# A change to a kernel

A Trainium2 kernel in raw Bass. Each change is traced through the code before it is run; then its result is given, and at the end why.

## The inputs

From the reference program:

~~~python
D_MODEL = 1024
BATCH = 1
SEQ = 256
DEPTH = 2
DEC_BATCH = 8
DEC_SEQ = 1
PAST_LEN = 2048
PAGE_SIZE = 128
N_LAYERS_A = (DEPTH + 1) // 2
N_LAYERS_B = DEPTH // 2
DN_HEADS = 8
DN_DK = 128
DN_DV = 128
DN_QK_W = DN_HEADS * DN_DK
DN_V_W = DN_HEADS * DN_DV
CONV_WIDTH = 4
CONV_CH = 2 * DN_QK_W + DN_V_W
CHUNK = 64
POOL_WINDOWS = (2, 4, 8, 16)
POOL_GROUPS = len(POOL_WINDOWS)
POOL_W = D_MODEL
POOL_GW = POOL_W // POOL_GROUPS
POOL_BUF = max(POOL_WINDOWS) - 1
N_MEM = 256
X_HEADS = 4
X_DH = 128
X_W = X_HEADS * X_DH
D_FF = 2816
N_EXPERTS = 8
TOP_K = 2
D_FF_EXPERT = 3584
A_IN_W = CONV_CH + DN_V_W + 2 * DN_HEADS + X_W
A_MIX_W = DN_V_W + X_W
B_IN_W = POOL_W + X_W
B_MIX_W = POOL_W + X_W
EPS = 1e-6
kernel_name = "hybrid_deltanet_pool_memxattn_decode_step"
_drawn_inputs = setup_inputs
def setup_inputs(seed: int = 0) -> dict:
    key = jax.random.key(seed)
    ks = iter(jax.random.split(key, 40))
    def nrm(shape, scale):
        return jax.random.normal(next(ks), shape, jnp.float32) * scale
    def gain(shape):
        return 1.0 + nrm(shape, 0.1)
    na, nb = N_LAYERS_A, N_LAYERS_B
    return {
        'x_prompt': nrm((BATCH, SEQ, D_MODEL), 1.0),
        'x_sample': nrm((DEC_BATCH, DEC_SEQ, D_MODEL), 1.0),
        'state_dn': nrm((na, DEC_BATCH, DN_HEADS, DN_DK, DN_DV), 0.1),
        'state_dn_conv': nrm((na, DEC_BATCH, CONV_WIDTH - 1, CONV_CH), 1.0),
        'state_pool': nrm((nb, DEC_BATCH, POOL_BUF, POOL_W), 1.0),
        'cache_mem_k': nrm((DEPTH, DEC_BATCH, N_MEM, X_HEADS, X_DH), 1.0),
        'cache_mem_v': nrm((DEPTH, DEC_BATCH, N_MEM, X_HEADS, X_DH), 1.0),
        'mem_prompt': nrm((BATCH, N_MEM, D_MODEL), 1.0),
        'a_norm1': gain((na, D_MODEL)),
        'a_w_in': nrm((na, D_MODEL, A_IN_W), D_MODEL ** -0.5),
        'a_conv_w': nrm((na, CONV_WIDTH, CONV_CH), CONV_WIDTH ** -0.5),
        'a_a_log': jnp.log(jax.random.uniform(next(ks), (na, DN_HEADS), jnp.float32, 1.0, 16.0)),
        'a_dt_bias': -4.0 + nrm((na, DN_HEADS), 0.5),
        'a_o_norm': gain((na, DN_DV)),
        'a_w_out': nrm((na, A_MIX_W, D_MODEL), A_MIX_W ** -0.5),
        'a_norm2': gain((na, D_MODEL)),
        'a_ffn_wi': nrm((na, D_MODEL, 2 * D_FF), D_MODEL ** -0.5),
        'a_ffn_wo': nrm((na, D_FF, D_MODEL), D_FF ** -0.5),
        'b_norm1': gain((nb, D_MODEL)),
        'b_w_in': nrm((nb, D_MODEL, B_IN_W), D_MODEL ** -0.5),
        'b_pool_w': nrm((nb, POOL_GROUPS, POOL_GW, POOL_GW), POOL_GW ** -0.5),
        'b_pool_scale': gain((nb, POOL_W)),
        'b_w_out': nrm((nb, B_MIX_W, D_MODEL), B_MIX_W ** -0.5),
        'b_norm2': gain((nb, D_MODEL)),
        'b_router': nrm((nb, D_MODEL, N_EXPERTS), D_MODEL ** -0.5),
        'b_moe_wi': nrm((nb, N_EXPERTS, D_MODEL, 2 * D_FF_EXPERT), D_MODEL ** -0.5),
        'b_moe_wo': nrm((nb, N_EXPERTS, D_FF_EXPERT, D_MODEL), D_FF_EXPERT ** -0.5),
        'm_norm': gain((DEPTH, D_MODEL)),
        'm_w_k': nrm((DEPTH, D_MODEL, X_W), D_MODEL ** -0.5),
        'm_w_v': nrm((DEPTH, D_MODEL, X_W), D_MODEL ** -0.5),
        'final_norm': gain((D_MODEL,)),
    }
def setup_inputs(seed=0):
    import zlib
    import numpy as np
    out = dict(_drawn_inputs(seed))
    spreads = {}
    factors = {}
    for name, (base, spread) in spreads.items():
        noise = np.random.default_rng([zlib.crc32(name.encode()), seed]).standard_normal(out[name].shape)
        drawn = base * np.exp(spread * noise) if base else spread * noise
        out[name] = __import__('jax').numpy.asarray(drawn.astype(out[name].dtype))
    for name, factor in factors.items():
        out[name] = (out[name] * factor).astype(out[name].dtype)
    return out
~~~

## The kernel

This version passes the check below. Parts that the changes do not touch are left out, as marked.

~~~python
from contextlib import ExitStack
import numpy as np
import concourse.bass as bass
from concourse import mybir
F32 = mybir.dt.float32
F32R = mybir.dt.float32r
I32 = mybir.dt.int32
ALU = mybir.AluOpType
ACT = mybir.ActivationFunctionType
AX = mybir.AxisListType.X
P = 128
D = 1024
KD = D // P
SEQ, NS = 256, 8
T = SEQ + NS
H = 8
NCH = SEQ // P
CW = 4
CT = 24
PRE = CW - 1 + SEQ + CW * NS
ACTW = PRE - (CW - 1)
S0 = SEQ + CW - 1
XH = 4
NM = 256
MT = NM // P
BH = NS * XH
DBH = NS * H
# ... lines 28 to 31 left out
KE = FE // P
SG, SL = 3, 32
C = SG * SL
ROUNDS = -(-T // C)
PW = 15
PCOL = PW + SEQ + (PW + 1) * NS
EPS = 1e-6
DCH = 2048
DRAW = 2
DSET = 2
ARENA = DRAW * DCH + DSET * 2 * DCH
WREG = 28672
FQ = FE // 8
# ... lines 45 to 53 left out
LOADS = [3] * RDOWN + [2] * (RUP - RDOWN)
GATHER_BANK = [4, 6, 7]
# ... lines 56 to 61 stand in the diff
POOL_ORDER = [6, 7, 4, 5, 2, 3, 0, 1]
# ... lines 63 to 76 left out
HALVED = [n for n, (kind, _) in enumerate(DENSE) if SPLIT[kind]]
TURN = {n: q for q, n in enumerate(HALVED)}
# ... lines 79 to 85 stand in the diff
CINV = CTIE + E * E
CN = CINV + 4 * 16
# ... lines 88 to 93 left out
def build(nc, ins, outs):
    ctx = ExitStack()
    with ctx:
# ... lines 97 to 100 left out
        consts = sb("consts", CN)
# ... lines 102 to 109 left out
        ubuf = sb("ubuf", KD * T)
# ... lines 111 to 114 left out
        ring = at("ring", 0, WREG, F32)
# ... lines 116 to 118 left out
        PP = [ctx.enter_context(nc.psum_tensor(f"PP{i}", [P, 1024], F32)) for i in range(4)]
        def bank(b):
            return PP[b // 2][:, (b % 2) * 512:(b % 2) * 512 + 512]
        ident = consts[:, CIDENT:CIDENT + P]
        tri = consts[:, CTRI:CTRI + P]
# ... lines 124 to 130 stand in the diff
        u = ubuf[:, :].rearrange("p (k t) -> p k t", k=KD)
        def cut(buf, at, n):
            return buf[:, at:at + n]
        arena = ARENA
# ... lines 135 to 138 left out
        state = ring[:, DRAW * DCH:DRAW * DCH + DBH * P]
# ... lines 140 to 145 left out
        hidl = at("hidl", arena + FT * T, FT * T, F32R)
        uh = [None, at("uh1", arena + 2 * FT * T, KD * T, F32R)]
        ul = [None, at("ul1", arena + 2 * FT * T + KD * T, KD * T, F32R)]
        assert 2 * FT * T + 2 * KD * T <= WREG - ARENA
# ... lines 150 to 156 stand in the diff
        T64 = [cut(ring, arena + 5280 + 512 * c, 512).rearrange("p (x j) -> p x j", j=64) for c in range(2)]
# ... lines 158 to 162 left out
        gen = gat_("gen", 0, GEN)
# ... lines 164 to 171 left out
        cat = cut(gen, 1056, 12 * T).rearrange("p (m c) -> p m c", m=12)
# ... lines 173 to 175 left out
        SC = 8968
# ... lines 177 to 199 left out
        kq_diag = cut(gen, 4224, 2 * DBH * 16)
        TU = [cut(gen, SC + 512 * c, 512) for c in range(2)]
        Ub = [cut(gen, SC + 1024, 1024), cut(ubuf, 0, 1024)]
        vtok = [cut(gen, SC + 2048, 1024), cut(ring, 2048, 1024)]
# ... lines 204 to 210 stand in the diff
        DS = SC + 4096
        kq = cut(gen, DS, 128).rearrange("p (n c) -> p n c", c=2)
        v64 = cut(gen, DS + 128, 64)
        kqd = cut(gen, DS + 192, 64)
# ... lines 215 to 220 left out
        kpad, upad = (cut(ring, arena + 6400 + 128 * i, 128) for i in range(2))
        assert 4096 + 1744 <= 5840 and 6400 + 256 <= CT * PRE
        urow = cut(gen, DS + 576, 128)
# ... lines 224 to 249 left out
        spread = cut(gen, 8000, 3 * 2 * P)
# ... lines 251 to 276 left out
        cG, cnG, cdl, ceG, ctail, ceGl, lnb = (cut(small, 328 + 16 * i, 16) for i in range(7))
# ... lines 278 to 290 left out
        def s(name):
            if name not in names:
                names[name] = sem(name)
            return names[name]
# ... lines 295 to 329 left out
        def quad(b):
            return slice(32 * b, 32 * b + 32)
        def heads32(b):
            return b.rearrange("p (x j) -> p x j", j=32)
        def heads128(b):
            return b.rearrange("p (x j) -> p x j", j=P)
# ... lines 336 to 455 left out
        def _(pool):
# ... lines 457 to 478 left out
            pool.wait_ge(s("conv_state"), 2)
            store(outs["conv"], convio)
            def faded(k):
                for g in groups(k):
                    for q in range(4):
                        n = 16 * (k // 2) + 4 * q + g
# ... lines 485 to 493 stand in the diff
            pool.wait_ge(s("sd_cat"), 1)
# ... lines 495 to 512 stand in the diff
            pool.wait_ge(s("S_done"), 2)
            pool.dma_start(outs["S"], Sb).then_inc(s("kv_S_stored"), 16)
            pool.wait_ge(s("kv_S_stored"), 80)
            pool.memset(diag_b, 0.0).then_inc(s("diag_zero"), 1)
# ... lines 517 to 552 left out
        def _(a):
            own = [0]
            def link(ins_):
                own[0] += 1
                ins_.then_inc(s("act_own"), 1)
                a.wait_ge(s("act_own"), own[0])
# ... lines 559 to 650 left out
            def a_evict(t):
# ... lines 652 to 655 left out
                elif t < AZ:
# ... lines 657 to 660 left out
                    a.activation(smp[:, t - AQ, :, CW - 1], src[:, SEQ:T], ACT.Copy).then_inc(s("ain_out"), 1)
# ... lines 662 to 665 left out
            def decays(c):
                a.wait_ge(s("dl_neg"), c + 1)
# ... lines 668 to 673 stand in the diff
                    a.activation(vtok[0], PP[1][:, :], ACT.Copy).then_inc(s("dl_vt"), 1)
                    a.wait_ge(s("coef_dif"), 1)
                    for dst, src in ((ceG, cG), (ctail, cdl), (ceGl, cgt[:, 0:16]), (sgb[:, 0:64], sgt[:, 0:64])):
                        a.activation(dst, src, ACT.Exp).then_inc(s("coef_exp"), 1)
# ... lines 678 to 684 stand in the diff
                if t == 3:
                    a.wait_ge(s("diag_zero"), 1)
# ... lines 687 to 713 left out
                    a.activation(sqq[(t - 9) % 8], act[:, t - 9, :], ACT.Square).then_inc(s("l2_sq"), 1)
# ... lines 715 to 724 stand in the diff
                for g in groups(k):
                    for q in range(4):
# ... lines 727 to 762 stand in the diff
                    a.activation(half(wrow[c], g), bank(4 - 2 * c + g), ACT.Copy).then_inc(s("dl_u"), 1)
            cat_h = cath[0].rearrange("p (k t) -> p k t", t=T)
            parts = (slice(0, P), slice(P, T))
            def squares(c):
                sqv = sq.rearrange("p (k t) -> p k t", t=T)
                a.activation(sqv[:, :, parts[c]], cat[:, 0:H, parts[c]], ACT.Square).then_inc(s("on_sq"), 1)
            def head_root(c):
                a.wait_ge(s("on_mm"), 2 * c + 1)
# ... lines 771 to 785 stand in the diff
            a.wait_ge(s("on_done"), 1)
            a.activation(cat_h[:, 0:H, parts[0]], cat[:, 0:H, parts[0]], ACT.Copy).then_inc(s("m_hi"), 1)
            a.wait_ge(s("state_stored0"), 32)
            dense_high(a, AT["a_out", 0])
            a.wait_ge(s("dl_o"), 2)
            a.activation(cat[:, 0:H, SEQ - P:SEQ], PP[2][:, :].rearrange("p (m c) -> p m c", m=H), ACT.Copy).then_inc(s("dl_cat"), 1)
# ... lines 792 to 824 left out
            def pool_high(n):
                for q in range(2 * n, 2 * n + 2):
                    m = POOL_ORDER[q]
                    a.wait_ge(s("pm_mm"), q + 1)
                    a.activation(cat_hb[:, m, :], bank(POOL_BANK[q])[:, 0:T], ACT.Copy, scale=gains[:, GPS + m:GPS + m + 1])\
# ... lines 830 to 836 stand in the diff
            next_high(AT["b_in", 2])
# ... lines 838 to 907 left out
        def _(v):
            own = [0]
            def link(ins_):
                own[0] += 1
                ins_.then_inc(s("dve_own"), 1)
                v.wait_ge(s("dve_own"), own[0])
# ... lines 914 to 1102 left out
            v.tensor_copy(cio[:, :, 0:3], pre[:, :, SEQ:SEQ + 3]).then_inc(s("conv_state"), 1)
# ... lines 1104 to 1110 left out
            def cols64(m0):
                return act[:, m0:m0 + H, S0:S0 + CW * (NS - 1) + 1:CW].rearrange("p x b -> p b x")
            def as_bx(b):
                return b.rearrange("p (b x) -> p b x", x=H)
            def by_group(b):
# ... lines 1116 to 1137 stand in the diff
                    .then_inc(s("dl_neg"), 1)
            def key_triangle(c):
                v.wait_ge(s("dl_dt"), H * (c + 1))
                v.wait_ge(s("dl_kk"), c + 1)
                v.tensor_tensor(MTb[c], PP[2 - c][:, :], DT[c], ALU.mult).then_inc(s("dl_mt"), 1)
            def triangle(c):
                v.wait_ge(s("dl_mt"), c + 1)
# ... lines 1145 to 1151 stand in the diff
                upper = TU[c][:, HALF:2 * HALF]
                link(v.tensor_tensor(heads32(upper), heads32(bank(4 - 2 * c)[:, 0:HALF]), pair32.unsqueeze(1).to_broadcast([P, H, 32]),
# ... lines 1154 to 1163 stand in the diff
                lower, upper = TU[c][:, 0:HALF], TU[c][:, HALF:2 * HALF]
# ... lines 1165 to 1172 stand in the diff
            def pair_blocks(c):
                v.wait_ge(s("dl_z"), 2 * LV + c + 1)
                for b in (2, 0):
                    ins_ = v.tensor_scalar(heads128(Ub[c])[quad(b), :, quad(b + 1)], heads32(bank(4 - 2 * c)[quad(b), HALF:2 * HALF]),
                                           -1.0, None, ALU.mult)
                ins_.then_inc(s("dl_un"), 1)
# ... lines 1179 to 1182 left out
            def state_sum(k):
                for i, g in enumerate(groups(k)):
                    v.wait_ge(s("sd_outer"), 2 * k + i + 1)
                    if k < FADES:
                        v.wait_ge(s("faded"), 2 * k + i + 1)
                    else:
                        v.wait_ge(s("faded_late"), 2 * (k - FADES) + i + 1)
                    v.tensor_tensor(state_part(k, g), state_part(k, g), heads128(bank(6 + i)), ALU.add).then_inc(s("state_new"), 1)
            def sample_rows():
                v.wait_ge(s("sd_mm"), 2)
                rk = bank(7)[:, 2 * P:3 * P].rearrange("p (g i c) -> p i g c", g=4, c=2)
                egs, bs = sgb[:, 0:64], sgb[:, 64:128]
                v.wait_ge(s("sd_rows"), 1)
                link(v.tensor_tensor(by_group(t64), rk[:, :, :, 0], by_group(egs), ALU.mult))
                link(v.tensor_tensor(u64, v64, t64, ALU.subtract))
                link(v.tensor_tensor(u64, u64, bs, ALU.mult))
                v.tensor_copy(padded(upad), by_group(u64))
                v.tensor_tensor(by_group(qku), rk[:, :, :, 1], by_group(egs), ALU.mult).then_inc(s("sd_u"), 1)
                v.wait_ge(s("sd_u"), 1)
                link(v.tensor_tensor(t64, bank(7)[:, 0:64], u64, ALU.mult))
                v.tensor_tensor(cat[:, 0:H, SEQ:T].rearrange("p x b -> p b x"), as_bx(t64), as_bx(qku), ALU.add)\
                    .then_inc(s("sd_cat"), 1)
            v.wait_ge(s("conv_state"), 2)
            decay_mask(0)
            v.wait_ge(s("dl_tok"), 2)
            v.tensor_copy(vtok[1], PP[1][:, :]).then_inc(s("dl_vt"), 1)
# ... lines 1209 to 1249 stand in the diff
            def gated(c):
                v.wait_ge(s("on_sq"), c + 1)
                link(v.scalar_tensor_tensor(out=cat[:, 0:H, parts[c]], in0=z[:, :, parts[c]], scalar=gains[:, GON:GON + 1],
                                            in1=cat[:, 0:H, parts[c]], op0=ALU.mult, op1=ALU.mult))
            def head_inverse(c):
                v.wait_ge(s("head_rt"), c + 2)
                v.reciprocal(rs[:, parts[c]], rt[:, parts[c]]).then_inc(s("head_inv"), 1)
            def cat_low(k0, k1, cols):
# ... lines 1258 to 1260 left out
                v.tensor_tensor(lo[:, k0:k1, cols], cat[:, k0:k1, cols], hi[:, k0:k1, cols].bitcast(F32), ALU.subtract)\
# ... lines 1262 to 1268 stand in the diff
            v.wait_ge(s("on_mm"), 2)
            v.tensor_tensor(cat[:, 0:H, parts[0]], cat[:, 0:H, parts[0]], heads(PP[0][:, :]), ALU.mult).then_inc(s("on_done"), 1)
            cat_low(0, H, parts[0])
# ... lines 1272 to 1611 left out
        def _(t_):
# ... lines 1613 to 1731 left out
                tile(bank(A_BANK[t])[:, 0:T], w, (t % 2) * P, (uh[0], ul[0]), T, square).then_inc(s("ain_mm"), 1)
# ... lines 1733 to 1807 left out
            def cols(c):
                return slice(c * P, (c + 1) * P)
            def head(x):
                return slice(x * P, (x + 1) * P)
            def grow(c, out):
# ... lines 1813 to 1822 stand in the diff
                mm.then_inc(s("dl_tok"), 1)
            def blocks32(out, left, right):
                for x in range(H):
                    for b in range(4):
                        mm = pe.matmul(out[quad(b), quad(x)], left(x, b), right(x, b), start=True, stop=True)
                return mm
            def key_block(c):
                return lambda x, b: MTb[c][quad(b), x * P + 32 * b:x * P + 32 * b + 32]
            def block_of(buf, at_=0):
                return lambda x, b: buf[quad(b), at_ + 32 * x:at_ + 32 * x + 32]
            def own(x, b):
                return ident[quad(b), quad(b)]
# ... lines 1835 to 1846 stand in the diff
                    for b in (0, 2):
                        mm = pe.matmul(bank(5 - 2 * c)[quad(b + 1), quad(x)], MTb[c][quad(b), x * P + 32 * (b + 1):x * P + 32 * (b + 2)],
# ... lines 1849 to 1855 stand in the diff
                for x in range(H):
                    for b in (0, 2):
                        mm = pe.matmul(bank(4 - 2 * c)[quad(b), HALF + 32 * x:HALF + 32 * x + 32], Y64[c][quad(b + 1), quad(x)],
# ... lines 1859 to 1878 stand in the diff
                    pe.wait_ge(s("state_new"), 2 * k)
                for i, g in enumerate(groups(k)):
                    pe.matmul(bank(6 + i), krow[quad(g), :], ublk[k // 2][quad(g), :], start=True, stop=True).then_inc(s("sd_outer"), 1)
            pe.wait_ge(s("conv_silu"), 24)
            pe.wait_ge(s("l2_done"), 2 * H)
# ... lines 1884 to 1887 left out
            pe.wait_ge(s("dl_vt"), 1)
            tokens(1, 16, PP[1])
            a_tile(33)
            pe.wait_ge(s("dl_neg"), 1)
            grow(1, PP[0])
# ... lines 1893 to 1955 stand in the diff
                pe.wait_ge(s("on_sq"), c + 1)
                for x in range(H):
                    j, r = x % 4, x // 4
                    mm = pe.matmul(out[32 * j:32 * j + 32, 0:n], pick[:, 31 - r:63 - r], sq[:, x * T + at_:x * T + at_ + n],
# ... lines 1960 to 1973 stand in the diff
            mm.then_inc(s("dl_tok"), 1)
            for x in range(H):
# ... lines 1976 to 1998 stand in the diff
                mm = pe.matmul(PP[1][:, head(x)], ktail[1][:, head(x)], wrow[1][:, head(x)], start=True, stop=True)
            mm.then_inc(s("dl_ds"), 1)
            pe.wait_ge(s("dl_cat"), 1)
# ... lines 2002 to 2243 left out
def kernel(**inputs):
# ... lines 2245 to 2266 left out
    J, I = i[:, None], i[None, :]
# ... lines 2268 to 2274 stand in the diff
    consts = np.concatenate([J == I, J <= I, J < I, np.where(J <= I, 0.0, -1e30)] + lvl
# ... lines 2276 to 2331 left out
~~~

## The check

Each version is built for the chip and then run in the instruction-level simulator with its race detector on. The run must end, and the outputs must be finite and agree with the reference within bounds. A version can fail by a data race, a semaphore race, a deadlock, NaN or inf, wrong values, a read of memory that it has not written, or a refusal by the build. The simulator fills memory that was never written with NaN and refuses most reads of bytes that still belong to an earlier tile.

## Change 1, to the kernel above

~~~diff
--- before.py
+++ after.py
@@ -56,6 +56,17 @@
 EARLIER = [2, 2, 2, 2, 3, 3, 2] + [0] * 9
 LV = 5
 HALF = H * 32
+SPREADS = [("spread", 0, 0), ("spread", 0, 1)]
+for lv in range(1, LV):
+    SPREADS += [("y", lv, 0)] + [("turn", lv - 1, 1)] * (lv > 1) + [("turn", 0, 0), ("turn", 0, 1)] * (lv == 1)
+    SPREADS += [("spread", lv, 0)] * (lv < LV - 1) + [("y", lv, 1)]
+    SPREADS += [("turn", lv, 0), ("spread", lv, 1)] * (lv < LV - 1)
+ON_ACT = {step: i + 1 for i, step in enumerate(SPREADS)}
+ROWS_OUT = [("spread", 0, 0), ("masked", 0, 0), ("spread", 0, 1), ("masked", 0, 1)]
+for lv in range(1, LV):
+    for c in range(2):
+        ROWS_OUT += [("y", lv, c)] + [("spread", lv, c)] * (lv < LV - 1)
+ON_DVE = {step: i + 1 for i, step in enumerate(ROWS_OUT)}
 KINDS = [("mkv", 8, 2048, True), ("a_in", 18, 2048, True),
          ("a_out", 8, 12 * P, True), ("wi", 22, 2048, True),
          ("wo", 16, FT // 2 * P, True), ("b_in", 6, 2048, True), ("vc1", 1, 2048, False), ("b_out", 8, 12 * P, True)]
@@ -79,7 +90,7 @@
 RUN = {n: ("mkv", "a_in").count(k) or 2 * ("a_out", "wi", "wo", "b_in").count(k) or 3 for n, (k, _) in enumerate(DENSE)}
 CHUNKS = {"aout": "a_out", "wo": "wo", "bout": "b_out"}
 CIDENT, CTRI, CSTRI, CNEG, CLVL = 0, P, 2 * P, 3 * P, 4 * P
-CPAIR = CLVL + LV * 32
+CPAIR = CLVL + (LV - 1) * 32
 CUNIT = CPAIR + 32
 CIOTA = CUNIT + 32
 CTIE = CIOTA + P
@@ -124,7 +135,7 @@
         stri = consts[:, CSTRI:CSTRI + P]
         neg = consts[:, CNEG:CNEG + P]
         iota = consts[:, CIOTA:CIOTA + P]
-        step32 = [consts[:, CLVL + 32 * lv:CLVL + 32 * lv + 32] for lv in range(LV)]
+        step32 = consts[:, CLVL:CLVL + (LV - 1) * 32].rearrange("p (l j) -> p l j", l=LV - 1)
         pair32 = consts[:, CPAIR:CPAIR + 32]
         unit32 = consts[:, CUNIT:CUNIT + 32]
         h = hbuf[:, :].rearrange("p (k t) -> p k t", k=KD)
@@ -150,7 +161,7 @@
         DT = [cut(ring, arena, 1024), cut(ring, 3072, 1024)]
         MTb = [cut(ring, arena + 1024, 1024), cut(ring, 0, 1024)]
         kdec = cut(ring, 1024, 1024)
-        Y32 = [cut(ring, arena + 3168 + 256 * c, 256) for c in range(2)]
+        UC = [cut(ring, arena + 3168 + 256 * c, 256) for c in range(2)]
         Y64 = [cut(ring, arena + 3680 + 256 * c, 256) for c in range(2)]
         Y128 = [cut(ring, arena + 4192 + 512 * c, 512) for c in range(2)]
         T64b = cut(ring, arena + 5280, 1024)
@@ -204,7 +215,9 @@
         ktail = [cut(gen, SC + 3072, 1024), cut(gen, 0, 1024)]
         wrow = [cut(gen, 4224, 1024), cut(ubuf, 1024, 1024)]
         Sb = cut(gen, SC + 5840, 1024)
-        eg = cut(gen, SC + 6864, 1024)
+        steps = [cut(ring, arena + 4192, 1024), Sb]
+        Yw = [T64b, cut(ubuf, 1024, 1024)]
+        qd = cut(gen, SC + 6864, 1024)
         WT = cut(ring, 3072, 1024)
         PT = [DT[0].rearrange("p (x c) -> p x c", x=H), cat[:, 0:H, P:2 * P]]
         assert 6864 + 1024 <= SCN
@@ -485,9 +498,53 @@
                         ins_ = pool.tensor_scalar(state[:, n * P:(n + 1) * P], state[:, n * P:(n + 1) * P], sgb[:, n:n + 1], None, ALU.mult)
                     ins_.then_inc(s("faded_late"), 1)
             pool.wait_ge(s("dl_dt"), H)
-            for b in (Ub[0], Ub[1], T64b):
+            for b in (Ub[0], Ub[1], *Yw):
                 pool.memset(b, 0.0).then_inc(s("diag_zero"), 1)
-            pool.wait_ge(s("diag_zero"), 6)
+            pool.memset(kpad, 0.0)
+            pool.memset(upad, 0.0).then_inc(s("diag_zero"), 1)
+            pool.wait_ge(s("diag_zero"), 8)
+            pool.wait_ge(s("dl_dt"), 2 * H + 1)
+            pool.wait_ge(s("l2_done"), 2 * H)
+            pool.tensor_tensor(heads128(qd), act[:, 0:H, P:SEQ], heads128(qd), ALU.mult).then_inc(s("dl_ud"), 1)
+            def diagonal(lv, c):
+                pool.wait_ge(s("dl_tu"), 2 * lv + c + 1)
+                for b in range(2):
+                    ins_ = pool.tensor_copy(heads128(Ub[c])[quad(b), :, quad(b)], heads32(TU[c][:, 0:HALF])[quad(b)])
+                ins_.then_inc(s("dl_ud"), 1)
+            def cols64(m0):
+                return act[:, m0:m0 + H, S0:S0 + CW * (NS - 1) + 1:CW].rearrange("p x b -> p b x")
+            def sample_columns():
+                pool.wait_ge(s("ain_mm"), 36)
+                pool.tensor_copy(kq[:, :, 0].rearrange("p (b x) -> p b x", x=H), cols64(8))
+                pool.tensor_copy(kq[:, :, 1].rearrange("p (b x) -> p b x", x=H), cols64(0))
+                pool.tensor_copy(v64.rearrange("p (b x) -> p b x", x=H), cols64(16)).then_inc(s("sd_in"), 1)
+            def sample_blocks():
+                pool.wait_ge(s("sd_in"), 1)
+                for c in range(2):
+                    for g in range(4):
+                        pool.tensor_copy(kq_diag[:, 32 * g + c:32 * g + c + 130 * 15 + 1:130], kq[:, g:DBH:4, c])
+                pool.tensor_copy(kpad.rearrange("p (g c) -> p c g", g=4)[:, 0:16, :], kq[:, :, 0].rearrange("p (i g) -> p i g", g=4))
+                pool.tensor_tensor(kqd, kq[:, :, 0], kq[:, :, 1], ALU.mult).then_inc(s("sd_in"), 1)
+            pool.wait_ge(s("dl_ud"), 1)
+            diagonal(0, 0)
+            diagonal(0, 1)
+            pool.wait_ge(s("dl_ud"), 3)
+            sample_columns()
+            pool.wait_ge(s("sd_in"), 1)
+            diagonal(1, 0)
+            pool.wait_ge(s("dl_ud"), 4)
+            sample_blocks()
+            pool.wait_ge(s("sd_in"), 2)
+            diagonal(1, 1)
+            for lv in range(2, LV - 1):
+                for c in range(2):
+                    diagonal(lv, c)
+            for c in range(2):
+                pool.wait_ge(s("dl_tu"), 2 * (LV - 1) + c + 1)
+                for b in range(2):
+                    ins_ = pool.tensor_copy(heads128(Ub[c])[quad(b), :, quad(b)], heads32(TU[c][:, HALF:2 * HALF])[quad(b)])
+                ins_.then_inc(s("dl_ud"), 1)
+            pool.wait_ge(s("dl_ud"), 11)
             pool.wait_ge(s("sd_mm"), 1)
             faded(FADES)
             pool.wait_ge(s("sd_row"), 3)
@@ -495,18 +552,9 @@
             for r in range(4):
                 pool.tensor_tensor(ublk[r].rearrange("p (n c) -> p n c", c=P), urow.unsqueeze(1).to_broadcast([P, 4, P]),
                                    own16[:, 4 * r:4 * r + 4].unsqueeze(2).to_broadcast([P, 4, P]), ALU.mult).then_inc(s("sd_in"), 1)
-            pool.wait_ge(s("sd_in"), 5)
-            for c in range(2):
-                pool.wait_ge(s("dl_tu"), 2 * (LV - 1) + c + 1)
-                for b in range(2):
-                    ins_ = pool.tensor_copy(heads128(Ub[c])[quad(b), :, quad(b)], heads32(TU[c][:, HALF:2 * HALF])[quad(b)])
-                ins_.then_inc(s("dl_ud"), 1)
-            pool.wait_ge(s("dl_ud"), 2)
+            pool.wait_ge(s("sd_in"), 6)
             for k in range(FADES + 1, 8):
                 faded(k)
-            pool.wait_ge(s("dl_eg"), 1)
-            pool.wait_ge(s("dl_kk"), 4)
-            pool.tensor_tensor(act[:, 0:H, P:SEQ], act[:, 0:H, P:SEQ], heads128(eg), ALU.mult).then_inc(s("dl_qd"), 1)
             for i in range(4):
                 pool.wait_ge(s("state_new"), 4 * (i + 1))
                 pool.dma_start(outs["state"][i], state[:, i * DCH:(i + 1) * DCH]).then_inc(s(f"state_stored{i // 2}"), 16)
@@ -668,6 +716,17 @@
                 for x in range(H):
                     a.activation(DT[c][:, x * P:(x + 1) * P], DT[c][:, x * P:(x + 1) * P], ACT.Exp,
                                  bias=cnG[:, c * H + x:c * H + x + 1]).then_inc(s("dl_dt"), 1)
+            def diagonal(lv, c):
+                a.wait_ge(s("dl_tu"), 2 * lv + c + 1)
+                a.activation(heads128(Ub[c])[quad(2), :, quad(2)], heads32(TU[c][:, 0:HALF])[quad(2)], ACT.Copy).then_inc(s("dl_ev"), 1)
+            def y_blocks(lv, c):
+                a.wait_ge(s("dl_y"), 2 * (lv - 1) + c + 1)
+                for b in range(2):
+                    ins_ = a.activation(heads128(Yw[c])[quad(b), :, quad(b)], heads32(bank(5 - 2 * c)[:, 0:HALF])[quad(b)], ACT.Copy)
+                ins_.then_inc(s("dl_ev"), 1)
+            def turned(lv, c):
+                a.wait_ge(s("dl_tr"), 2 * lv + c + 1)
+                a.activation(UC[c], bank(4 - 2 * c)[:, HALF:2 * HALF], ACT.Copy).then_inc(s("dl_ev"), 1)
             for t in range(36):
                 if t == 33:
                     a.wait_ge(s("dl_tok"), 1)
@@ -678,7 +737,15 @@
                     decays(0)
                 if t == 34:
                     decays(1)
-                    a.activation(eg, PP[0][:, :], ACT.Exp).then_inc(s("dl_eg"), 1)
+                    a.activation(qd, PP[0][:, :], ACT.Exp).then_inc(s("dl_dt"), 1)
+                if t == 35:
+                    a.wait_ge(s("dl_tok"), 3)
+                    for x in range(H):
+                        ins_ = a.activation(kdec[:, x * P:(x + 1) * P], PP[0][:, x * P:(x + 1) * P], ACT.Copy, scale=ceG[:, H + x:H + x + 1])
+                    ins_.then_inc(s("dl_vt"), 1)
+                    a.wait_ge(s("diag_zero"), 8)
+                    diagonal(0, 0)
+                    diagonal(0, 1)
                 a_evict(t)
                 if t % 2:
                     next_high(AT["a_in", t // 2])
@@ -715,10 +782,32 @@
                 if t == 26:
                     a.wait_ge(s("l2_mm"), 4)
                     a.activation(l2root, bank(3)[:, 0:ACTW], ACT.Sqrt, bias=epsc[:, 0:1]).then_inc(s("head_rt"), 1)
+            y_blocks(1, 0)
+            turned(0, 0)
+            turned(0, 1)
+            diagonal(1, 0)
+            y_blocks(1, 1)
+            turned(1, 0)
+            diagonal(1, 1)
+            y_blocks(2, 0)
+            turned(1, 1)
+            diagonal(2, 0)
+            y_blocks(2, 1)
+            turned(2, 0)
+            diagonal(2, 1)
+            y_blocks(3, 0)
+            turned(2, 1)
+            diagonal(3, 0)
+            y_blocks(3, 1)
+            turned(3, 0)
+            diagonal(3, 1)
             a.wait_ge(s("sd_mm"), 1)
             a.activation(kqrow, bank(6)[:, 0:P], ACT.Copy).then_inc(s("sd_row"), 1)
+            y_blocks(4, 0)
+            turned(3, 1)
             a.wait_ge(s("sd_rows"), 1)
             a.activation(krow, bank(7)[:, P:2 * P], ACT.Copy).then_inc(s("sd_row"), 1)
+            y_blocks(4, 1)
             def half(b, g):
                 return b[:, g * 512:(g + 1) * 512]
             def faded(k):
@@ -727,36 +816,31 @@
                         n = 16 * (k // 2) + 4 * q + g
                         ins_ = a.activation(state[:, n * P:(n + 1) * P], state[:, n * P:(n + 1) * P], ACT.Copy, scale=sgb[:, n:n + 1])
                     ins_.then_inc(s("faded"), 1)
-            def whole_blocks(c):
-                a.wait_ge(s("dl_tu"), 2 * (LV - 1) + c + 1)
+            def key_quads(c):
                 for b in (2, 3):
                     a.activation(heads128(Ub[c])[quad(b), :, quad(b)], heads32(TU[c][:, HALF:2 * HALF])[quad(b)], ACT.Copy)
+            def first_half(c):
+                a.wait_ge(s("dl_tu"), 2 * (LV - 1) + c + 1)
                 for b in range(2):
                     a.activation(T64[c][quad(b), :, quad(b)], heads32(TU[c][:, 0:HALF])[quad(b)], ACT.Copy)
-            faded(0)
-            a.wait_ge(s("dl_kt"), 2)
-            for x in range(H):
-                ins_ = a.activation(kdec[:, x * P:(x + 1) * P], PP[0][:, x * P:(x + 1) * P], ACT.Copy, scale=ceG[:, H + x:H + x + 1])
-            ins_.then_inc(s("dl_vt"), 1)
-            a.wait_ge(s("sd_rows"), 2)
-            a.activation(urow, bank(6)[:, P:2 * P], ACT.Copy).then_inc(s("sd_row"), 1)
-            faded(1)
-            faded(2)
-            a.wait_ge(s("diag_zero"), 6)
-            for c in range(2):
-                whole_blocks(c)
+            evicted = len(ON_ACT)
+            first_half(0)
             for c in range(2):
                 a.wait_ge(s("dl_y"), 2 * (LV - 1) + c + 1)
                 a.activation(Y64[c], bank(5 - 2 * c)[:, 0:HALF], ACT.Copy).then_inc(s("dl_ev"), 1)
-            faded(3)
+            first_half(1)
             for c in range(2):
                 a.wait_ge(s("dl_z"), 2 * LV + c + 1)
                 a.activation(T64[c][quad(1), :, quad(0)], heads32(bank(4 - 2 * c)[quad(1), 0:HALF]), ACT.Copy, scale=-1.0)\
                     .then_inc(s("dl_ev"), 1)
+                key_quads(c)
             for c in range(2):
                 a.wait_ge(s("dl_y"), 2 * LV + c + 1)
                 a.activation(Y128[c][64:128], bank(5 - 2 * c)[64:128, :], ACT.Copy).then_inc(s("dl_ev"), 1)
-            faded(4)
+            faded(0)
+            a.wait_ge(s("sd_rows"), 2)
+            a.activation(urow, bank(6)[:, P:2 * P], ACT.Copy).then_inc(s("sd_row"), 1)
+            faded(1)
             def solved(c):
                 for g in range(2):
                     a.wait_ge(s("dl_uu"), 2 * c + g + 1)
@@ -771,15 +855,18 @@
                 a.activation(rt[:, parts[c]], bank(6 + c)[:, 0:parts[c].stop - parts[c].start], ACT.Sqrt,
                              bias=epsc[:, 0:1], scale=1.0 / P).then_inc(s("head_rt"), 1)
             solved(0)
+            faded(2)
             a.wait_ge(s("dl_tok"), 5)
             for g in range(2):
                 a.activation(half(WT, g), bank(g), ACT.Copy, scale=-1.0).then_inc(s("dl_u"), 1)
+            a.wait_ge(s("dl_o"), 1)
+            a.activation(cat[:, 0:H, parts[0]], PP[0][:, :].rearrange("p (m c) -> p m c", m=H), ACT.Copy).then_inc(s("dl_cat"), 1)
+            faded(3)
+            solved(1)
+            faded(4)
             a.wait_ge(s("att_cat"), 2)
             a.wait_ge(s("sd_outer"), 16)
             a.activation(cat_h[:, H:H + XH, :], cat[:, H:H + XH, :], ACT.Copy).then_inc(s("m_hi"), 1)
-            a.wait_ge(s("dl_o"), 1)
-            a.activation(cat[:, 0:H, parts[0]], PP[0][:, :].rearrange("p (m c) -> p m c", m=H), ACT.Copy).then_inc(s("dl_cat"), 1)
-            solved(1)
             a.wait_ge(s("dl_cat"), 1)
             squares(0)
             head_root(0)
@@ -830,7 +917,7 @@
                         .then_inc(s("m_hi"), 1)
             next_high(AT["b_in", 0])
             next_high(AT["b_in", 1])
-            a.wait_ge(s("diag_zero"), 7)
+            a.wait_ge(s("diag_zero"), 9)
             a.wait_ge(s("bin_out"), XH)
             sample_query(1)
             prompt_exp(1, 0)
@@ -1116,22 +1203,9 @@
                 return b.rearrange("p (i g) -> p i g", g=4)
             def padded(b):
                 return b.rearrange("p (g c) -> p c g", g=4)[:, 0:16, :]
-            def sample_columns():
-                v.wait_ge(s("conv_state"), 2)
-                v.wait_ge(s("att_o"), 2)
+            def sample_groups():
                 v.wait_ge(s("ain_mm"), 36)
-                v.tensor_copy(kq[:, :, 0].rearrange("p (b x) -> p b x", x=H), cols64(8))
-                v.tensor_copy(kq[:, :, 1].rearrange("p (b x) -> p b x", x=H), cols64(0))
-                v.memset(kpad, 0.0)
-                v.memset(upad, 0.0)
                 v.reduce_sum(own16, ident.rearrange("p (g c) -> p c g", g=4)[:, 0:16, :], AX)
-                link(v.tensor_copy(as_bx(v64), cols64(16)))
-                v.wait_ge(s("diag_zero"), 3)
-                for c in range(2):
-                    for g in range(4):
-                        v.tensor_copy(kq_diag[:, 32 * g + c:32 * g + c + 130 * 15 + 1:130], kq[:, g:DBH:4, c])
-                v.tensor_copy(padded(kpad), by_group(kq[:, :, 0]))
-                v.tensor_tensor(kqd, kq[:, :, 0], kq[:, :, 1], ALU.mult).then_inc(s("sd_in"), 1)
             def decay_mask(c):
                 v.wait_ge(s("dl_grow"), c + 1)
                 v.tensor_tensor(heads(DT[c]), heads(PP[0][:, :]), neg.unsqueeze(1).to_broadcast([P, H, P]), ALU.add)\
@@ -1145,7 +1219,7 @@
                 v.wait_ge(s("dl_kk"), 3 + c)
                 v.tensor_tensor(PT[c], heads(PP[0][:, :]), heads(DT[c]), ALU.mult).then_inc(s("dl_pt"), 1)
             def key_rows(c):
-                v.wait_ge(s("dl_tok"), 3 + c)
+                v.wait_ge(s("dl_tok"), 4 - c)
                 v.tensor_tensor(heads(ktail[c]), heads(PP[0][:, :]), per_head(c, ctail), ALU.mult).then_inc(s("dl_kt"), 1)
             def first_blocks(c):
                 v.wait_ge(s("dl_z"), c + 1)
@@ -1154,10 +1228,20 @@
                                      ALU.mult))
                 link(v.tensor_tensor(heads32(upper), heads32(upper), unit32.unsqueeze(1).to_broadcast([P, H, 32]), ALU.add))
                 v.transpose(TU[c][:, 0:HALF], upper).then_inc(s("dl_tu"), 1)
-            def step_rows_(lv, c):
+            def diagonal(lv, c):
+                v.wait_ge(s("dl_tu"), 2 * lv + c + 1)
+                v.tensor_copy(heads128(Ub[c])[quad(3), :, quad(3)], heads32(TU[c][:, 0:HALF])[quad(3)]).then_inc(s("dl_ym"), 1)
+            def masked(c):
+                if c:
+                    v.wait_ge(s("ain_mm"), 36)
+                v.tensor_tensor(steps[c].rearrange("p (l x j) -> p l x j", l=LV - 1, j=32),
+                                heads32(bank(4 - 2 * c)[:, 0:HALF]).unsqueeze(1).to_broadcast([P, LV - 1, H, 32]),
+                                step32.unsqueeze(2).to_broadcast([P, LV - 1, H, 32]), ALU.mult).then_inc(s("dl_ym"), 1)
+            def y_blocks(lv, c):
                 v.wait_ge(s("dl_y"), 2 * (lv - 1) + c + 1)
-                v.tensor_tensor(heads32(Y32[c]), heads32(bank(5 - 2 * c)[:, 0:HALF]), step32[lv].unsqueeze(1).to_broadcast([P, H, 32]),
-                                ALU.mult).then_inc(s("dl_ym"), 1)
+                for b in range(2, 4):
+                    ins_ = v.tensor_copy(heads128(Yw[c])[quad(b), :, quad(b)], heads32(bank(5 - 2 * c)[:, 0:HALF])[quad(b)])
+                ins_.then_inc(s("dl_ym"), 1)
             def new_blocks(lv, c):
                 v.wait_ge(s("dl_tu"), 2 * (lv - 1) + c + 1)
                 v.wait_ge(s("dl_z"), 2 * lv + c + 1)
@@ -1165,8 +1249,6 @@
                 whole = v.tensor_tensor(lower, lower, bank(4 - 2 * c)[:, 0:HALF], ALU.subtract)
                 if lv < LV - 1:
                     whole.then_inc(s("dl_tu"), 1)
-                    v.wait_ge(s("dl_tu"), 2 * lv + c + 1)
-                    v.transpose(upper, lower)
                 else:
                     link(whole)
                     v.transpose(upper, lower).then_inc(s("dl_tu"), 1)
@@ -1209,41 +1291,39 @@
             key_triangle(0)
             decay_mask(1)
             key_triangle(1)
+            v.wait_ge(s("diag_zero"), 8)
             first_blocks(0)
-            sample_columns()
+            diagonal(0, 0)
+            masked(0)
             first_blocks(1)
-            step_rows_(1, 0)
+            diagonal(0, 1)
+            masked(1)
+            y_blocks(1, 0)
             v.wait_ge(s("coef_exp"), 4)
-            key_rows(0)
-            step_rows_(1, 1)
+            key_rows(1)
             new_blocks(1, 0)
+            diagonal(1, 0)
+            y_blocks(1, 1)
+            sample_groups()
             new_blocks(1, 1)
-            step_rows_(2, 0)
-            key_rows(1)
-            step_rows_(2, 1)
-            new_blocks(2, 0)
-            sample_rows()
-            new_blocks(2, 1)
+            diagonal(1, 1)
+            for lv in range(2, LV):
+                for c in range(2):
+                    y_blocks(lv, c)
+                    new_blocks(lv, c)
+                    if lv < LV - 1:
+                        diagonal(lv, c)
             triangle(0)
-            step_rows_(3, 0)
-            step_rows_(3, 1)
-            state_sum(0)
-            new_blocks(3, 0)
-            new_blocks(3, 1)
-            state_sum(1)
-            triangle(1)
-            step_rows_(4, 0)
-            step_rows_(4, 1)
-            state_sum(2)
-            new_blocks(4, 0)
-            new_blocks(4, 1)
-            state_sum(3)
-            v.wait_ge(s("diag_zero"), 6)
             pair_blocks(0)
             pair_blocks(1)
-            state_sum(4)
+            sample_rows()
+            key_rows(0)
             half_blocks(0)
             half_blocks(1)
+            triangle(1)
+            state_sum(0)
+            state_sum(1)
+            state_sum(2)
             state_sum(5)
             state_sum(6)
             parts = (slice(0, P), slice(P, T))
@@ -1262,7 +1342,8 @@
                     .then_inc(s("m_lo"), 1)
             v.wait_ge(s("dl_ds"), 1)
             v.tensor_copy(Sb, PP[2][:, :]).then_inc(s("S_done"), 1)
-            state_sum(7)
+            for k in range(3, 8):
+                state_sum(k)
             cat_low(H, H + XH, slice(0, T))
             gated(0)
             head_inverse(0)
@@ -1813,10 +1894,11 @@
                 for x in range(H):
                     mm = pe.matmul(out[:, head(x)], gg[:, c, x:x + 1].to_broadcast([P, P]), tri, start=True, stop=True)
                 mm.then_inc(s("dl_grow"), 1)
-            def gram(c, m1, out):
-                for x in range(H):
+            def gram(c, m1, out, heads=range(H)):
+                for x in heads:
                     mm = pe.matmul(out[:, head(x)], act[:, 8 + x, cols(c)], act[:, m1 + x, cols(c)], start=True, stop=True)
-                mm.then_inc(s("dl_kk"), 1)
+                if H - 1 in heads:
+                    mm.then_inc(s("dl_kk"), 1)
             def tokens(c, m0, out):
                 for x in range(H):
                     mm = pe.transpose(out[:, head(x)], act[:, m0 + x, cols(c)], ident)
@@ -1835,12 +1917,34 @@
             def pairs(c):
                 pe.wait_ge(s("dl_mt"), c + 1)
                 blocks32(bank(4 - 2 * c)[:, 0:HALF], own, key_block(c)).then_inc(s("dl_z"), 1)
+            def spread_in(lv, c):
+                pe.wait_ge(s("dl_ev"), ON_ACT["spread", lv, c])
+                pe.wait_ge(s("dl_ym"), ON_DVE["spread", lv, c])
+                pe.wait_ge(s("dl_ud"), 1 + 2 * lv + c + 1)
             def step_y(lv, c):
-                pe.wait_ge(s("dl_tu"), 2 * (lv - 1) + c + 1)
-                blocks32(bank(5 - 2 * c)[:, 0:HALF], key_block(c), block_of(TU[c])).then_inc(s("dl_y"), 1)
+                spread_in(lv - 1, c)
+                if lv == 1:
+                    pe.wait_ge(s("dl_ym"), ON_DVE["masked", 0, c])
+                for x in range(H):
+                    at_ = (lv - 1) * HALF + 32 * x
+                    mm = pe.matmul(bank(5 - 2 * c)[quad(x % 4), x // 4 * P:x // 4 * P + P], steps[c][:, at_:at_ + 32], Ub[c][:, head(x)],
+                                   start=True, stop=True)
+                mm.then_inc(s("dl_y"), 1)
             def step_z(lv, c):
-                pe.wait_ge(s("dl_ym"), 2 * (lv - 1) + c + 1)
-                blocks32(bank(4 - 2 * c)[:, 0:HALF], block_of(TU[c], HALF), block_of(Y32[c])).then_inc(s("dl_z"), 1)
+                pe.wait_ge(s("dl_ym"), ON_DVE["y", lv, c])
+                pe.wait_ge(s("dl_ev"), max(ON_ACT["y", lv, c], ON_ACT["turn", lv - 1, c]))
+                for n in range(H):
+                    mm = pe.matmul(bank(4 - 2 * c)[quad(n % 4), n // 4 * P:n // 4 * P + P], UC[c][:, 32 * n:32 * n + 32], Yw[c][:, head(n)],
+                                   start=True, stop=True)
+                mm.then_inc(s("dl_z"), 1)
+            def turn(lv, c):
+                pe.wait_ge(s("dl_tu"), 2 * lv + c + 1)
+                if lv == 0:
+                    pe.wait_ge(s("dl_ym"), ON_DVE["masked", 0, c])
+                for x in range(H):
+                    at_ = HALF + x // 4 * P
+                    mm = pe.matmul(bank(4 - 2 * c)[quad(x % 4), at_:at_ + P], TU[c][:, 32 * x:32 * x + 32], ident, start=True, stop=True)
+                mm.then_inc(s("dl_tr"), 1)
             def pair_y(c):
                 pe.wait_ge(s("dl_tu"), 2 * (LV - 1) + c + 1)
                 for x in range(H):
@@ -1849,7 +1953,7 @@
                                        TU[c][quad(b), quad(x)], start=True, stop=True)
                 mm.then_inc(s("dl_y"), 1)
             def pair_z(c):
-                pe.wait_ge(s("dl_ev"), c + 1)
+                pe.wait_ge(s("dl_ev"), len(ON_ACT) + c + 1)
                 upper = block_of(TU[c], HALF)
                 for x in range(H):
                     pe.matmul(bank(4 - 2 * c)[quad(1), quad(x)], upper(x, 1), Y64[c][quad(1), quad(x)], start=True, stop=True)
@@ -1859,20 +1963,20 @@
                                        upper(x, b + 1), start=True, stop=True)
                 mm.then_inc(s("dl_z"), 1)
             def half_y(c):
-                pe.wait_ge(s("dl_ev"), 2 + c + 1)
+                pe.wait_ge(s("dl_ev"), len(ON_ACT) + 2 + c + 1)
                 for x in range(H):
                     mm = pe.matmul(bank(5 - 2 * c)[64:128, 64 * x:64 * x + 64], MTb[c][0:64, x * P + 64:(x + 1) * P], T64[c][0:64, x, :],
                                    start=True, stop=True)
                 mm.then_inc(s("dl_y"), 1)
             def half_z(c):
-                pe.wait_ge(s("dl_ev"), 4 + c + 1)
+                pe.wait_ge(s("dl_ev"), len(ON_ACT) + 4 + c + 1)
                 pe.wait_ge(s("dl_un"), c + 1)
                 for x in range(H):
                     mm = pe.matmul(bank(4 - 2 * c)[0:64, 64 * x:64 * x + 64], Y128[c][64:128, 64 * x:64 * x + 64],
                                    Ub[c][64:128, x * P + 64:(x + 1) * P], start=True, stop=True)
                 mm.then_inc(s("dl_z"), 1)
             def outer(k):
-                pe.wait_ge(s("sd_in"), k // 2 + 2)
+                pe.wait_ge(s("sd_in"), k // 2 + 3)
                 if k == 0:
                     pe.wait_ge(s("sd_cat"), 1)
                 else:
@@ -1893,63 +1997,68 @@
             a_tile(34)
             pe.wait_ge(s("dl_vt"), 2)
             gram(1, 8, PP[1])
+            pe.wait_ge(s("dl_neg"), 2)
+            pe.wait_ge(s("dl_dt"), 2 * H + 1)
+            tokens(1, 8, PP[0])
             pairs(0)
+            pairs(1)
             a_tile(35)
-            pairs(1)
             step_y(1, 0)
-            pe.wait_ge(s("dl_neg"), 2)
-            pe.wait_ge(s("dl_eg"), 1)
-            tokens(0, 8, PP[0])
+            turn(0, 0)
+            step_z(1, 0)
+            turn(0, 1)
             step_y(1, 1)
-            step_z(1, 0)
+            turn(1, 0)
+            step_z(1, 1)
+            step_y(2, 0)
+            turn(1, 1)
+            pe.wait_ge(s("dl_vt"), 3)
+            pe.wait_ge(s("dl_kt"), 1)
+            gram(0, 0, PP[0], range(4))
+            step_z(2, 0)
+            step_y(2, 1)
+            turn(2, 0)
+            gram(0, 0, PP[0], range(4, H))
+            step_z(2, 1)
+            step_y(3, 0)
+            turn(2, 1)
+            def sample_sums(n0, n1):
+                for n in range(n0, n1):
+                    g = n % 4
+                    mm = pe.matmul(bank(6)[32 * g:32 * g + 32, 0:P], kq_diag[:, 32 * n:32 * (n + 1)], state[:, n * P:(n + 1) * P],
+                                   start=(n < 4), stop=(n >= DBH - 4))
+                return mm
             pe.wait_ge(s("ain_out"), 36)
-            pe.wait_ge(s("sd_in"), 1)
+            pe.wait_ge(s("sd_in"), 2)
             pe.wait_ge(s("state_loaded"), 32)
-            for n in range(DBH):
-                g = n % 4
-                if n == DBH // 2:
-                    pe.wait_ge(s("state_late"), 32)
-                mm = pe.matmul(bank(6)[32 * g:32 * g + 32, 0:P], kq_diag[:, 32 * n:32 * (n + 1)], state[:, n * P:(n + 1) * P],
-                               start=(n < 4), stop=(n >= DBH - 4))
-            mm.then_inc(s("sd_mm"), 1)
+            sample_sums(0, DBH // 2)
+            step_z(3, 0)
+            step_y(3, 1)
+            turn(3, 0)
+            pe.wait_ge(s("state_late"), 32)
+            sample_sums(DBH // 2, DBH).then_inc(s("sd_mm"), 1)
+            step_z(3, 1)
+            step_y(4, 0)
+            turn(3, 1)
             pe.matmul(bank(7)[:, 0:64], ones[:, :], kqd, start=True, stop=True)
             pe.transpose(bank(7)[:, P:2 * P], kpad, ident).then_inc(s("sd_rows"), 1)
-            step_z(1, 1)
-            step_y(2, 0)
-            pe.wait_ge(s("dl_kt"), 1)
-            tokens(1, 8, PP[0])
+            step_z(4, 0)
+            step_y(4, 1)
             pe.wait_ge(s("sd_row"), 2)
             pe.transpose(bank(7)[:, 2 * P:3 * P], kqrow, ident).then_inc(s("sd_mm"), 1)
-            step_y(2, 1)
-            step_z(2, 0)
-            step_z(2, 1)
-            pe.wait_ge(s("sd_u"), 1)
-            pe.wait_ge(s("sd_row"), 2)
-            pe.transpose(bank(6)[:, P:2 * P], upad, ident).then_inc(s("sd_rows"), 1)
-            pe.wait_ge(s("dl_vt"), 3)
-            gram(0, 0, PP[0])
-            step_y(3, 0)
-            step_y(3, 1)
-            outer(0)
-            step_z(3, 0)
-            step_z(3, 1)
-            outer(1)
-            pe.wait_ge(s("dl_pt"), 1)
-            gram(1, 0, PP[0])
-            step_y(4, 0)
-            step_y(4, 1)
-            outer(2)
-            step_z(4, 0)
             step_z(4, 1)
-            outer(3)
             pair_y(0)
             pair_y(1)
-            outer(4)
+            pe.wait_ge(s("dl_pt"), 1)
+            tokens(0, 8, PP[0])
             pair_z(0)
             pair_z(1)
+            pe.wait_ge(s("sd_u"), 1)
+            pe.transpose(bank(6)[:, P:2 * P], upad, ident).then_inc(s("sd_rows"), 1)
             half_y(0)
             half_y(1)
-            outer(5)
+            pe.wait_ge(s("dl_kt"), 2)
+            gram(1, 0, PP[0])
             half_z(0)
             half_z(1)
             def head_sums(c, out, at_, n):
@@ -1960,14 +2069,14 @@
                                    start=(r == 0), stop=(r == H // 4 - 1))
                 mm.then_inc(s("on_mm"), 1)
             pe.wait_ge(s("dl_un"), 3)
-            pe.wait_ge(s("dl_ud"), 1)
+            pe.wait_ge(s("dl_ud"), 10)
             for x in range(H):
                 mm = pe.matmul(PP[2][:, head(x)], Ub[0][:, head(x)], vtok[0][:, head(x)], start=True, stop=True)
                 if x % 4 == 3:
                     mm.then_inc(s("dl_uu"), 1)
-            outer(6)
+            outer(0)
             pe.wait_ge(s("dl_un"), 4)
-            pe.wait_ge(s("dl_ud"), 2)
+            pe.wait_ge(s("dl_ud"), 11)
             pe.wait_ge(s("dl_pt"), 2)
             for x in range(H):
                 mm = pe.matmul(PP[0][:, head(x)], kdec[:, head(x)], Ub[1][:, head(x)], start=True, stop=True)
@@ -1976,23 +2085,28 @@
                 pe.wait_ge(s("dl_u"), x // 4 + 1)
                 mm = pe.matmul(PP[2][:, head(x)], ktail[0][:, head(x)], wrow[0][:, head(x)], start=True, stop=True)
             mm.then_inc(s("dl_ds"), 1)
-            outer(7)
+            outer(1)
             pe.wait_ge(s("dl_u"), 4)
             for x in range(H):
                 mm = pe.matmul(PP[0][:, head(x)], wrow[0][:, head(x)], PT[0][:, x, :], start=True, stop=True)
             mm.then_inc(s("dl_o"), 1)
+            outer(2)
             pe.wait_ge(s("S_done"), 1)
             for x in range(H):
                 pe.matmul(PP[1][:, head(x)], Ub[1][:, head(x)], vtok[1][:, head(x)], start=True, stop=False)
                 mm = pe.matmul(PP[1][:, head(x)], WT[:, head(x)], Sb[:, head(x)], start=False, stop=True)
                 if x % 4 == 3:
                     mm.then_inc(s("dl_uu"), 1)
-            pe.wait_ge(s("dl_qd"), 1)
+            outer(3)
             for x in range(H):
                 pe.wait_ge(s("dl_u"), 4 + x // 4 + 1)
-                pe.matmul(PP[2][:, head(x)], Sb[:, head(x)], act[:, x, cols(1)], start=True, stop=False)
+                pe.matmul(PP[2][:, head(x)], Sb[:, head(x)], qd[:, head(x)], start=True, stop=False)
                 mm = pe.matmul(PP[2][:, head(x)], wrow[1][:, head(x)], PT[1][:, x, :], start=False, stop=True)
             mm.then_inc(s("dl_o"), 1)
+            outer(4)
+            outer(5)
+            outer(6)
+            outer(7)
             pe.wait_ge(s("state_new"), 16)
             head_sums(0, bank(6), 0, P)
             for x in range(H):
@@ -2268,7 +2382,7 @@
     def step_mask(j, i, lv):
         return ((i >> (lv + 1)) == (j >> (lv + 1))) & (((i >> lv) & 1) == 1) & (((j >> lv) & 1) == 0)
     q32, f32 = J % 32, I[:, 0:32]
-    lvl = [step_mask(f32, q32, lv) for lv in range(LV)]
+    lvl = [step_mask(q32, f32, lv) for lv in range(1, LV)]
     lvl += [-1.0 * step_mask(q32, f32, 0), q32 == f32]
     tie = (np.arange(E)[None, :] < np.arange(E)[:, None]).reshape(1, -1)
     cinv = np.stack([1.0 / np.minimum(np.arange(16) + 1, 2 << g) for g in range(4)]).reshape(1, -1)
~~~

### Trace

1. The hunks in diff order.
   - Tables SPREADS/ON_ACT count `dl_ev` and ROWS_OUT/ON_DVE count `dl_ym`.
   - `CPAIR` shrinks to four masks, and `step32` becomes one view.
   - Y32 becomes UC. New names are `steps` (arena+4192 and Sb) and `Yw` (T64b and ubuf 1024). `eg` becomes `qd`.
   - Pool gets the `Yw`/kpad/upad memsets, the `qd` product, the diagonal copies, and the sample columns and blocks.
   - ACT gets `diagonal`, `y_blocks` and `turned`. kdec moves to t == 35, and the `faded` calls move.
   - The `diag_zero` wait goes from 7 to 9.
   - DVE swaps `sample_columns` for `sample_groups`, waits `dl_tok` 4 - c, adds `masked`, and has a new main order. `state_sum(7)` becomes `for k in range(3, 8)`.
   - PE splits `gram`, rewrites `step_y`/`step_z`, adds `turn`, and moves `outer(k)` to the end.
   - The host masks lose level 0 and swap arguments.

2. Do the ACT counts match the table? The table runs spread00=1, spread01=2, y10=3, turn00=4, turn01=5, spread10=6, y11=7, turn10=8, spread11=9, y20=10, and ends y40=22, turn31=23, y41=24. ACT issues the two diagonals at t == 35, then `y_blocks(1, 0)`, `turned(0, 0)`, `turned(0, 1)`, `diagonal(1, 0)` and so on to `y_blocks(4, 1)`, in that order. Y64 gives 25 and 26, T64 27 and 28, Y128 29 and 30, which match `len(ON_ACT) + c + 1`, `+ 2` and `+ 4`.

3. DVE issues diagonal00, masked0, diagonal01, masked1, y10, diagonal10, y11, diagonal11, then y and diagonal per level, exactly as ROWS_OUT lists them. Pool's `dl_ud` is 1 for `qd`, 2 to 9 for levels 0 to 3, and 10 and 11 at the end. PE asks for `1 + 2 * lv + c + 1`, then 10 and 11.

4. Is the new algebra right? `step_y` puts head x = 4r+q, block b, at quad q, column 128r+32b. `y_blocks` files it in `Yw` slot n = 4r+b, diagonal q. `turn` places the transposed lower block at the same n. `step_z` returns it to quad b, column 128r+32q = 32x, which is what `new_blocks` subtracts. Masking M[k,i] with i in the second half and k in the first gives the old masked Y, since lower is block diagonal at that level.

5. T64b is shared by `Yw[0]` and T64. Do leftovers spoil the required zeros? Rows of quad 0 hold data at columns 128x to 128x+31, and rows of quad 1 at 128x+32 to 128x+63. In the 64-wide layout these are the diagonal blocks of even slots, which `first_half` overwrites. It waits for `dl_tu` 9 and 10, after the last `step_z` reads.

6. kdec (ACT) and `key_rows(1)` (DVE) both read PP[0] after `dl_tok` 3. The Trainium skill's PSUM page counts two engines reading one bank × quadrant as a collision. DVE first passes `y_blocks(1, 0)`, which needs `dl_y` 1; that needs `step_y(1, 0)`, which waits for `dl_ev` 1. ACT posts it after kdec on its strict FIFO queue, so the reads are ordered. `ceG` as scale is safe too: `dl_tok` 3 follows `dl_dt` 17, posted by a later ACT instruction.

7. ACT and DVE split banks 5 and 3 by quads 0-1 and 2-3, different quadrants of a bank. `turn` writes the upper half only after `dl_tu` and, at level 0, `masked`. `step_z` waits for the turned eviction.

8. Pool counts: `diag_zero` is 3 earlier, then four memsets, then upad, giving 8, and diag_b makes 9. `sd_in` is 1, 2, then 3 to 6; `outer(0)` asks for 3. The `att_o` 2 wait is dropped for `sample_columns`; the place of those PE matmuls is left out, so nothing is concluded from it.

9. Does the solve advance at its crossings? `step_z(4, 0)` needs ev 23. ACT reaches it after kqrow, whose `sd_mm` 1 PE has already issued. krow needs `sd_rows` 1, issued before `step_z(4, 0)`. `y_blocks(4, 1)` follows. No cycle lies there.

10. Now the tail. PE issues `outer(0)` after the first `dl_uu` matmuls, then the WT and `dl_ds` matmuls, `outer(1)`, `dl_o`, `outer(2)`, then `pe.wait_ge(s("S_done"), 1)`, and only later `outer(3)`. After the `dl_o` 2 matmuls come `outer(4)`, `outer(5)`, `outer(6)` and `outer(7)`. Each `outer` adds 2 to `sd_outer`, so at the `S_done` wait its value is at most 6.

11. DVE's order after `triangle(1)` is `state_sum(0)`, `state_sum(1)`, `state_sum(2)`, then the unchanged context lines `state_sum(5)` and `state_sum(6)`. Only after them come `v.wait_ge(s("dl_ds"), 1)` and `v.tensor_copy(Sb, PP[2][:, :]).then_inc(s("S_done"), 1)`. Are lines 5 and 6 really kept? They carry no minus sign, and the later loop `range(3, 8)` names 5 and 6 again, so each is called twice.

12. Run it. `state_sum(0)` to `state_sum(2)` take `sd_outer` 1 to 6 and leave `state_new` at 6. `state_sum(5)`, i = 0, waits for `sd_outer` >= 2*5+0+1 = 11. PE stands at `S_done` >= 1 with `sd_outer` = 6. The first `S_done` increment sits behind `state_sum(5)` on DVE. Could another instruction supply it? Pool awaits `S_done` 2, so a second increment exists in lines left out, but the final state needs the second `dl_ds`, which PE issues after this wait. Neither side moves.

13. In the old order PE issued `outer(5)` and `outer(6)` before its `S_done` wait, so `state_sum(5)` and `state_sum(6)` could finish first. Moving the outers removed that. Beyond the stall, the repeated sums would add the outer banks twice, but the run does not get that far.

14. Weighing: the solve counts, aliases and PP[0] reads close. The DVE/PE cycle over `sd_outer` 11 and `S_done` 1 holds on every schedule and precedes any wrong output. The forecast is a deadlock.

Verdict before the run: it deadlocks (chance of passing: 3 in 100).

### Result

The version deadlocked.

~~~text
DeadlockException: Deadlock detected!
simulate(): machine quiescent with 50 timeline(s) still parked — deadlock:
  core 0 I-158: parked on SemWait { wait: SyncWait { sync_type: semaphore, id: 129, ant_name: Some("dl_uu"), wait_mode: sem_ge_imm, wait_value: Some(4), wait_reg: None }, receive_overhead_ns: 0 }
  core 0 I-1707: parked on SemWait { wait: SyncWait { sync_type: semaphore, id: 157, ant_name: Some("state_new"), wait_mode: sem_ge_imm, wait_value: Some(8), wait_reg: None }, receive_overhead_ns: 8 }
  core 0 I-2365: parked on SemWait { wait: SyncWait { sync_type: semaphore, id: 129, ant_name: Some("dl_uu"), wait_mode: sem_ge_imm, wait_value: Some(3), wait_reg: None }, receive_overhead_ns: 8 }
  core 0 I-3518: parked on SemWait { wait: SyncWait { sync_type: semaphore, id: 212, ant_name: Some("sd_outer"), wait_mode: sem_ge_imm, wait_value: Some(11), wait_reg: None }, receive_overhead_ns: 11 }
[cut]
~~~

## Trying a fix

Steps 10 to 13 found it: `sd_outer` 11 is DVE's early `state_sum(5)`; `dl_uu` 3 and `state_new` 8 are ACT and Pool starving behind it. The message is cut before any `S_done` wait. The repair drops both early sums, since `range(3, 8)` repeats them.

~~~diff
--- before.py
+++ after.py
@@ -1325,6 +1325,4 @@
             state_sum(1)
             state_sum(2)
-            state_sum(5)
-            state_sum(6)
             parts = (slice(0, P), slice(P, T))
             def gated(c):
~~~

DVE now needs only `sd_outer` 6 before it posts `S_done`. PE then issues `outer(3)`, and each later outer waits for `state_new` 2k, which the loop supplies once per k, ending at 16. ACT posts `faded(3)` and `faded(4)` without needing the later sums. The main risk is a hidden race: the dropped `att_o` wait and the earlier kdec write both rest on lines left out. Chance of passing: 77 in 100.

The patched version passed the check.

The run confirms the cure and reports no race over the `att_o` wait or kdec, risks that rested on left-out lines; it was not run on a chip. "Only `sd_outer` 6" is false: `S_done` also needs `dl_ds` 1 and the `faded` waits. The patch gives up sums 5 and 6 ahead of `S_done`.

## Why change 1 failed

The deciding rule comes from the code: a wait must not stand ahead of the increment on which its own producer depends. Before the change, `outer(5)` and `outer(6)` stood ahead of PE's `S_done` wait, which protected the two early sums. A chip would hang too (not run); the Trainium skill's page "Debugging Trainium Hangs" lists unsatisfiable semaphore waits as a cause.

The trace in hindsight. The forecast was right, and steps 10 to 12 decided it. Step 9 holds a false number: it says that `step_z(4, 0)` needs ev 23, but its wait is `max(ON_ACT["y", 4, 0], ON_ACT["turn", 3, 0])`, the larger of 22 and 20, so 22. ACT posts 22 after kqrow as well, so the step's conclusion of no cycle there stands.

Step 12 infers from Pool's printed wait that a second `S_done` increment stands in lines left out, but keeps the order of the first on printed lines. Step 8 leaves the dropped `att_o` wait open because the matching PE lines are left out; the patched version drops it as well and passed, which clears it in the simulator and says nothing of a chip. Step 13's double addition was never reached, and the patched version does not have it, since each k is summed once there.

To carry over. When producer calls such as `outer(k)` are moved past a wait, recount how many increments precede that wait and compare them with every consumer call placed before the increment that releases it, including unchanged context lines that a new loop also covers.
